# A change to a kernel

A Trainium2 kernel in Tile. Each change is traced through the code before it is run; then its result is given, and at the end why.

## The inputs

From the reference program:

~~~python
D_MODEL = 1024
BATCH = 1
SEQ = 512
DEPTH = 1
GRID_W = 64
CTX_LEN = 256
N_MIXERS = 4
EPS = 1e-6
N_MOD = 6
FNET_GROUPS = 4
FNET_GROUP_DIM = D_MODEL // FNET_GROUPS
NA_HEADS = 16
NA_HEAD_DIM = D_MODEL // NA_HEADS
NA_WIN_ROWS = 8
NA_WIN_COLS = 16
SG_CHUNK = 128
SG_GROUPS = 4
SG_DIM = D_MODEL
SG_GROUP_DIM = SG_DIM // SG_GROUPS
ATT_HEADS = 16
ATT_KV_HEADS = 4
ATT_GROUP = ATT_HEADS // ATT_KV_HEADS
ATT_HEAD_DIM = D_MODEL // ATT_HEADS
ATT_Q_BLOCK = 128
ROPE_THETA = 10000.0
FFN_DIM = 2816
FFN_CONV = 3
MIX_WIDTH = D_MODEL
RWKV_WIDTH = MIX_WIDTH // 2
POOL_WIDTH = MIX_WIDTH - RWKV_WIDTH
HEAD_SIZE = 64
N_HEADS = RWKV_WIDTH // HEAD_SIZE
D_DECAY_LORA = max(32, int(round(1.8 * RWKV_WIDTH ** 0.5 / 32)) * 32)
D_AAA_LORA = max(32, int(round(1.8 * RWKV_WIDTH ** 0.5 / 32)) * 32)
D_GATE_LORA = max(32, int(round(0.6 * RWKV_WIDTH ** 0.8 / 32)) * 32)
POOL_WINDOWS = (2, 4, 8, 16)
N_POOL_GROUPS = len(POOL_WINDOWS)
RWKV_COLS = sum(SPLIT_SIZES[:6])
def setup_inputs(seed=0):
    out = dict(first_inputs(seed))
    for name, value in second_inputs(seed + 1).items():
        if name != "x":
            out[name + "_2"] = value
    return out
def setup_inputs(seed=0):
    import zlib
    import numpy as np
    out = dict(_drawn_inputs(seed))
    spreads = {}
    factors = {'b_mod': 4.217,
     'g_norm_mix': 8.0,
     'g_norm_ffn': 7.515,
     'b_ffn_conv': 38.191,
     'w_lora_up_2': 7.835,
     'a0_2': 4.908,
     'ln_b_2': 8.0,
     'k_k_2': 3.08}
    for name, (base, spread) in spreads.items():
        noise = np.random.default_rng([zlib.crc32(name.encode()), seed]).standard_normal(out[name].shape)
        drawn = base * np.exp(spread * noise) if base else spread * noise
        out[name] = jnp.asarray(drawn.astype(out[name].dtype))
    for name, factor in factors.items():
        out[name] = (out[name] * factor).astype(out[name].dtype)
    return out
~~~

## The kernel

This version passes the check below. Parts that the changes do not touch are left out, as marked.

~~~python
import math
import numpy as np
import concourse.bass as bass
import concourse.tile as tile
from concourse import mybir
F32 = mybir.dt.float32
F32R = mybir.dt.float32r
F16 = mybir.dt.float16
AF = mybir.ActivationFunctionType
ALU = mybir.AluOpType
MULT, ADD, SUB = ALU.mult, ALU.add, ALU.subtract
P = 128
S = 512
D = 1024
KD = D // P
FF = 2816
NF = FF // P
THIRDS = ((0, 8), (8, 15), (15, 22))
NPAIR = 4
NCH = S // P
C0 = math.exp(-0.5)
FSCALE = 1.0 / math.sqrt(512.0 * 256.0)
_VEC = [
    ("c", 8), ("b_mod", 48), ("g_mix", 8), ("g_ffn", 8), ("cw0", 22), ("cw1", 22), ("cw2", 22), ("cb", 22),
    ("g_final", 8), ("n1", 8), ("nm", 8), ("n2", 8), ("nf", 8),
    ("mu_g0", 1), ("mu_g1", 1), ("mu_r", 4), ("mu_k", 4), ("mu_v", 4),
    ("w0", 4), ("a0", 4), ("k_k", 4), ("k_a", 4), ("r_k", 4), ("ln_w", 4), ("ln_b", 4), ("pool_scale", 4),
    ("eps", 1), ("gneps", 1), ("sgn", 1),
]
_OFF = {}
_n = 0
for _name, _w in _VEC:
    _OFF[_name] = (_n, _w)
    _n += _w
NV = _n
def _cols(v):
    return np.ascontiguousarray(np.reshape(v, (-1, P)).T)
def _blocks(w):
    k, m = w.shape
    return np.ascontiguousarray(w.reshape(k // P, P, m // P, P).transpose(2, 1, 0, 3)).reshape(m // P, P, k)
def _consts():
# ... lines 42 to 56 left out
    cnt = np.zeros((P, 64))
    for gi, win in enumerate((2, 4, 8, 16)):
        cnt[:, gi * 16:(gi + 1) * 16] = 1.0 / np.minimum(np.arange(1, 17), win)
    c32 = np.concatenate([ident, blk, strict, incl, cnt], axis=1).astype(f)
# ... lines 61 to 68 left out
_VP = np.concatenate([np.r_[j * P + 64:j * P + P, j * P:j * P + 64] for j in range(NPAIR)])
def _layout(inp):
# ... lines 71 to 80 left out
    def glu(g, u):
        return np.ascontiguousarray(np.stack([_blocks(g), _blocks(u)], axis=1))
    up = a["w_ffn_up"][0]
    out["gu0"] = glu(up[:, :FF], up[:, FF:])
    out["dn0"] = _blocks(a["w_ffn_down"][0])
    out["gu1"] = glu(a["ffn1_w_gate_2"][0], a["ffn1_w_up_2"][0])
    out["dn1"] = _blocks(a["ffn1_w_down_2"][0])
    out["gu2"] = glu(a["ffn2_w_gate_2"][0], a["ffn2_w_up_2"][0])
    out["dn2"] = _blocks(a["ffn2_w_down_2"][0])
    out["fnet"] = _blocks(a["w_fnet_out"][0])
    wo = a["w_out_2"][0]
# ... lines 92 to 107 left out
    vec = np.zeros((P, NV), f)
    def put(name, v):
        o, n = _OFF[name]
        vec[:, o:o + n] = _cols(v)
    put("c", a["c"][0])
    put("b_mod", a["b_mod"][0][mp])
    put("g_mix", a["g_norm_mix"][0])
    put("g_ffn", a["g_norm_ffn"][0])
    for t in range(3):
        put("cw%d" % t, a["w_ffn_conv"][0, t])
    put("cb", a["b_ffn_conv"][0])
    put("g_final", a["g_final"])
    put("n1", a["ffn1_norm_2"][0])
    put("nm", a["mix_norm_2"][0])
    put("n2", a["ffn2_norm_2"][0])
    put("nf", a["final_norm_2"])
    mu = a["mu_shift_2"][0]
    z = np.zeros(64, f)
    put("mu_g0", np.concatenate([mu[1536:1600], z]))
    put("mu_g1", np.concatenate([mu[1600:1696], z[:32]]))
    put("mu_r", mu[0:512])
    put("mu_k", mu[512:1024])
    put("mu_v", mu[1024:1536][_VP])
    for n in ("w0", "a0", "k_k", "k_a", "r_k", "pool_scale"):
        put(n, a[n + "_2"][0].reshape(-1))
    for n in ("ln_w", "ln_b"):
        put(n, a[n + "_2"][0][_VP])
    put("eps", np.full(P, 1e-6, f))
    put("gneps", np.full(P, 64e-5, f))
    sg = np.ones(P, f)
    sg[0] = -1.0
    put("sgn", sg)
    out["vec"] = vec
    out["lmat"], out["c32"], out["c16"] = _consts()
    return out
def _build(nc, tc, A, outT, tap=None):
    PSUM = bass.MemoryType.PSUM
    V, SC, G, PE = nc.vector, nc.scalar, nc.gpsimd, nc.tensor
    if tap is None:
        def tap(name, ap):
            pass
    def tt(out, a, b, op, eng=V):
        eng.tensor_tensor(out=out, in0=a, in1=b, op=op)
    def stt(out, a, s, b, op0, op1):
        V.scalar_tensor_tensor(out=out, in0=a, scalar=s, in1=b, op0=op0, op1=op1)
    def act(out, a, func, scale=1.0, bias=0.0):
        SC.activation(out=out, in_=a, func=func, scale=scale, bias=bias)
    def pool(name, bufs=1, space=None):
        cm = tc.tile_pool(name=name, bufs=bufs) if space is None else tc.tile_pool(name=name, bufs=bufs, space=space)
        return cm, cm.__enter__()
    pp_cm, pp = pool("pp")
    wp_cm, wp = pool("wp", 3)
    vec = pp.tile([P, NV], F32, name="vec")
    nc.sync.dma_start(out=vec, in_=A["vec"])
    def vc(name, j=0, n=1):
        o, w = _OFF[name]
        return vec[:, o + j:o + j + n]
    h = [pp.tile([P, S], F32, name=f"h{k}") for k in range(KD)]
    xh = [pp.tile([P, S], F32R, name=f"xh{k}") for k in range(KD)]
    xl = [pp.tile([P, S], F32R, name=f"xl{k}") for k in range(KD)]
    ones = pp.tile([P, P], F32, name="ones")
    V.memset(ones, 1.0)
    R1 = pp.tile([P, S], F32, name="R1")
    st_acc = pp.tile([P, S], F32, name="st_acc")
    st_last = pp.tile([P, S], F32, name="st_last")
    def wsplit(raw, n):
        wh = wp.tile([P, 1024], F32R, tag="wh", name="wh")
        SC.copy(wh[:, :n], raw[:, :n])
        wl = wp.tile([P, 1024], F32R, tag="wl", name="wl")
        tt(wl[:, :n], raw[:, :n], wh[:, :n].bitcast(F32), SUB)
        return wh, wl
    def wload(ap, n):
        raw = wp.tile([P, 1024], F32, tag="raw", name="raw")
        nc.sync.dma_start(out=raw[:, :n], in_=ap)
        return wsplit(raw, n)
    def gemm(ps, w, ks, rh, rl, first, last, k0=0):
        wh, wl = w
        n = len(ks)
        for i, k in enumerate(ks):
            cs = slice((k0 + i) * P, (k0 + i + 1) * P)
            f, l = first and i == 0, last and i == n - 1
            PE.matmul(ps, wh[:, cs], rh[k], start=f, stop=False)
            PE.matmul(ps, wh[:, cs], rl[k], start=False, stop=False)
            PE.matmul(ps, wl[:, cs], rh[k], start=False, stop=l)
    def split(k, src, scale):
        act(xh[k], src, AF.Copy, scale=scale)
        stt(xl[k], src, scale, xh[k].bitcast(F32), MULT, SUB)
    class Stat:
        def __init__(self, pool, name, acc=None, last=None, n=S, bufs=2, tag="st_sq"):
            self.pool, self.name, self.i, self.n, self.bufs, self.tag = pool, name, 0, n, bufs, tag
            self.acc = pool.tile([P, n], F32, name=name + "_acc") if acc is None else acc
            self.last = pool.tile([P, n], F32, name=name + "_last") if last is None else last
        def add(self, src, scale=1.0):
            if self.i == 0:
                act(self.acc, src, AF.Square, scale=scale)
            elif self.i == KD - 1:
                act(self.last, src, AF.Square, scale=scale)
            else:
                sq = self.pool.tile([P, self.n], F32, tag=self.tag, name="sq", bufs=self.bufs)
                act(sq, src, AF.Square, scale=scale)
                tt(self.acc, self.acc, sq, ADD, eng=G)
            self.i += 1
        def sums(self, ps):
            PE.matmul(ps, ones, self.acc, start=True, stop=False)
            PE.matmul(ps, ones, self.last, start=False, stop=True)
            return ps
    def rstd(ps, out, scale=1.0 / D):
        act(out, ps, AF.Sqrt, scale=scale, bias=vc("eps"))
        V.reciprocal(out=out, in_=out)
    cact = pp.tile([P, 8], F32, name="cact")
    act(cact, vc("c", 0, 8), AF.Silu)
    warm = pp.tile([P, 1], F32, name="warm")
    act(warm, vc("eps"), AF.Sqrt)
    def mod_steps(ci, out, on_pool, accp, rawt, tmpt, bank):
        acc = accp.tile([P, D], F32, tag="macc", name=f"macc{ci}", bufs=2 if ci < 5 else 1)
        for k in range(KD):
            raw = rawt()
            nc.sync.dma_start(out=raw, in_=A["w_mod"][ci, k])
            if k == 0:
                act(acc, raw, AF.Copy, scale=cact[:, 0:1])
            elif on_pool:
                t = tmpt()
                act(t, raw, AF.Copy, scale=cact[:, k:k + 1])
                tt(acc, acc, t, ADD, eng=G)
            else:
                stt(acc, raw, cact[:, k:k + 1], acc, MULT, ADD)
            yield
        for hh in range(2):
            pm = bank("pm").rearrange("p (j n) -> p j n", j=4)
            for j in range(4):
                cs = slice((hh * 4 + j) * P, (hh * 4 + j + 1) * P)
                PE.matmul(pm[:, j, 0:96], acc[:, cs], ones[:, 0:96], start=True, stop=True)
            tt(out[:, hh * 4:hh * 4 + 4], pm[:, :, 0], vc("b_mod", ci * 8 + hh * 4, 4), ADD)
        yield
    def run(gen):
        for _ in gen:
            pass
    dp_cm, dp = pool("dp")
    dh = [dp.tile([P, S], F32R, name=f"dh{k}") for k in range(KD)]
    dl_ = [dp.tile([P, S], F32R, name=f"dl{k}") for k in range(KD)]
    modt = [pp.tile([P, 8], F32, name=f"mod{i}") for i in range(6)]
    gt1, sc2, sh2, gt2 = modt[2:]
    gs2 = pp.tile([P, 8], F32, name="gs2")
    ps_cm, psp = pool("ps0", 1, PSUM)
    def mmb(name="mm"):
        return psp.tile([P, S], F32, tag="mm", name=name, bufs=7)
    def auxb(name="aux"):
        return psp.tile([P, S], F32, tag="aux", name=name, bufs=1)
    sp_cm, sp = pool("sp")
    xab = [sp.tile([P, D], F32, name=f"xab{i}") for i in range(4)]
    for i in (0, 2, 1, 3):
        nc.sync.dma_start(out=xab[i], in_=A["xab"][i])
    lm = sp.tile([P, 2, 1024], F32, name="lm")
    for i in range(2):
        nc.sync.dma_start(out=lm[:, i, :], in_=A["lmat"][i])
    ssq = sp.tile([P, 4], F32, name="ssq")
    rs = sp.tile([P, 4], F32, name="rs")
    rsg = sp.tile([P, 1], F32, name="rsg")
    xe = [sp.tile([P, D], F32, name=f"xe{i}") for i in range(2)]
    xeo = sp.tile([P, D], F32, name="xeo")
    xo = [xab[0], xab[1]]
    def tbt():
        return sp.tile([P, D], F32, tag="tb", name="tb", bufs=2)
    for i in range(2):
        for q in (i, 2 + i):
            junk = tbt()
            SC.activation(out=junk, in_=xab[q], func=AF.Square, accum_out=ssq[:, q:q + 1])
        act(rs[:, i:4:2], ssq[:, i:4:2], AF.Sqrt, scale=1.0 / D, bias=vc("eps"))
        V.reciprocal(out=rs[:, i:4:2], in_=rs[:, i:4:2])
# ... lines 277 to 279 left out
        if i == 0:
# ... lines 281 to 283 left out
            stt(xeo, xab[0], rs[:, 0:1], tb2, MULT, ADD)
        stt(xo[i], xab[i], rs[:, i:i + 1], tb, MULT, SUB)
    gs1 = sp.tile([P, 8], F32, name="gs1")
    cnt_raw = [0]
    def rawt():
        cnt_raw[0] += 1
        if cnt_raw[0] <= 16 and cnt_raw[0] % 5 in (0, 2, 4):
            return wp.tile([P, D], F32, tag="raw", name="mraw")
        return sp.tile([P, D], F32, tag="mraw", name="mraw", bufs=2)
    def mod_in(ci, on_pool):
        rt = (lambda: sp.tile([P, D], F32, tag="mrawp", name="mraw", bufs=2)) if on_pool else rawt
        return mod_steps(ci, modt[ci], on_pool, sp, rt, tbt, auxb)
    def mod_half(ci):
        run(mod_in(ci, False))
        stt(gs1[:, 4 * ci:4 * ci + 4], modt[ci][:, 0:4], 1.0, vc("g_mix", 4 * ci, 4), ADD, MULT)
    def ldft(ct):
        cs = slice(ct * P, (ct + 1) * P)
        ps = mmb("zps")
        for (a, b, l0) in ((0, 129, xe[0]), (129, 257, xeo)):
            PE.matmul(ps[:, a:b], l0[:, cs], lm[:, 0, a:b], start=True, stop=False)
            PE.matmul(ps[:, a:b], xe[1][:, cs], lm[:, 1, a:b], start=False, stop=True)
        PE.matmul(ps[:, 257:512], xo[0][:, cs], lm[:, 0, 257:512], start=True, stop=False)
        PE.matmul(ps[:, 257:512], xo[1][:, cs], lm[:, 1, 257:512], start=False, stop=True)
        return ps
    def zevac(ct, ps):
        z = sp.tile([P, S], F32, tag="Z", name="Z", bufs=4)
        act(z, ps, AF.Copy, scale=gs1[:, ct:ct + 1])
        stt(z[:, 0:1], modt[ct // 4][:, 4 + ct % 4:5 + ct % 4], 512.0 * FSCALE, z[:, 0:1], MULT, ADD)
        return z
    def ddft(ct, Z):
        t = ct % 2
        ps = mmb("gps")
        for u in range(2):
            PE.matmul(ps[:, 0:257], lm[:, u, 512 + t * P:512 + (t + 1) * P], Z[u][:, 0:257], start=u == 0, stop=u == 1)
# ... lines 318 to 320 left out
        gsn = sp.tile([P, 255], F32, tag="gsn", name="gsn", bufs=2)
        SC.copy(gsn, ps[:, 257:512])
        F = sp.tile([P, S], F32, tag="F", name="F", bufs=1)
        tt(F[:, 2:256:2], ps[:, 1:128], gsn[:, 0:127], SUB)
        tt(F[:, 510:256:-2], ps[:, 1:128], gsn[:, 0:127], ADD)
        tt(F[:, 1:256:2], ps[:, 129:257], gsn[:, 127:255], SUB)
        tt(F[:, 511:256:-2], ps[:, 129:257], gsn[:, 127:255], ADD)
        V.tensor_copy(F[:, 0:257:256], ps[:, 0:129:128])
        SC.copy(xh[ct], F)
        tt(xl[ct], F, xh[ct].bitcast(F32), SUB)
        tap(f"F{ct}", F)
    for hf in range(2):
        lps = [ldft(4 * hf + c) for c in range(4)]
        mod_half(hf)
        for g in (2 * hf, 2 * hf + 1):
            Z = [zevac(2 * g + t, lps[2 * (g % 2) + t]) for t in range(2)]
            for t in range(2):
                ddft(2 * g + t, Z)
    def later_pool():
        yield from mod_in(4, True)
    def later_dve():
        yield from mod_in(2, False)
        yield from mod_in(3, False)
        stt(gs2, sc2, 1.0, vc("g_ffn", 0, 8), ADD, MULT)
        yield
    lat = [later_pool(), later_dve()]
    def adv(*n):
        for g, c in zip(lat, n):
            for _ in range(c):
                next(g, None)
    for k in range(4):
        nc.sync.dma_start(out=h[k], in_=A["xT"][k])
    adv(0, 2)
    st = Stat(sp, "s1", st_acc, st_last, bufs=1)
    fps = []
    def fevac(m):
        stt(h[m], fps[m], gt1[:, m:m + 1], h[m], MULT, ADD)
        st.add(h[m])
    for m in range(KD):
        w = wload(A["fnet"][m], 1024)
        if m < 4:
            nc.sync.dma_start(out=h[m + 4], in_=A["xT"][m + 4])
        ps = mmb("fps")
        gemm(ps, w, range(KD), xh, xl, True, True)
        adv(1, 2)
        fps.append(ps)
        if m >= 4:
            fevac(m - 4)
    for m in range(4, KD):
        fevac(m)
    adv(99, 99)
    for m in range(KD):
        act(dh[m], h[m], AF.Copy, scale=gs2[:, m:m + 1])
        stt(dl_[m], h[m], gs2[:, m:m + 1], dh[m].bitcast(F32), MULT, SUB)
    sp_cm.__exit__(None, None, None)
    fp_cm, fp = pool("f0")
    Ra = fp.tile([P, S], F32, name="Ra")
    Rb = fp.tile([P, S], F32, name="Rb")
    def zmake():
        rstd(st.sums(auxb("s1")), Ra)
        for k in range(KD):
            zz = fp.tile([P, S], F32, tag="cv", name="zz", bufs=2)
            tt(zz, h[k], Ra, MULT)
            z2 = fp.tile([P, S], F32, tag="sl", name="z2", bufs=2)
            act(z2, zz, AF.Identity, scale=gs2[:, k:k + 1], bias=sh2[:, k:k + 1])
            SC.copy(xh[k], z2)
            tt(xl[k], z2, xh[k].bitcast(F32), SUB)
            tap(f"z{k}", z2)
    def ffn(fp, mmb, gu, dn, hidden, down_scale, post, late, first=None, halves=False):
        ring = {}
        def put(f, hm):
            hh = fp.tile([P, S], F32R, tag="hmh", name="hmh", bufs=11)
            SC.copy(hh, hm)
            hl = fp.tile([P, S], F32R, tag="hml", name="hml", bufs=11)
            tt(hl, hm, hh.bitcast(F32), SUB)
            ring[f] = (hh, hl)
        def emit_up(f):
            ws = [wload(A[gu][f, i], 1024) for i in range(2)]
            pss = [mmb(f"up{i}") for i in range(2)]
            if f == 0:
                for k in range(KD):
                    for i in range(2):
                        gemm(pss[i], ws[i], [k], xh, xl, k == 0, k == KD - 1, k0=k)
                late()
            else:
                for i in range(2):
                    gemm(pss[i], ws[i], range(KD), xh, xl, True, True)
            put(f, hidden(f, pss[0], pss[1]))
        nxt = 0 if first is None else first(put)
        for ti, (a, b) in enumerate(THIRDS):
            for f in range(nxt, min(b + 1, NF)):
                emit_up(f)
            nxt = min(b + 1, NF)
            lastt = ti == len(THIRDS) - 1
            for hv in range(2 if lastt and halves else 1):
                tok = slice(256 * hv, 256 * hv + 256) if lastt and halves else slice(0, S)
                rh = {f: ring[f][0][:, tok] for f in range(a, b)}
                rl = {f: ring[f][1][:, tok] for f in range(a, b)}
                for m in range(KD):
                    w = wload(A[dn][m, :, a * P:b * P], (b - a) * P)
                    ps = mmb("dps")[:, 0:tok.stop - tok.start]
                    gemm(ps, w, range(a, b), rh, rl, True, True)
                    stt(h[m][:, tok], ps, down_scale(m), h[m][:, tok], MULT, ADD)
                    if lastt:
                        post(m, tok)
    def conv_hidden(f, pg, pu):
        t = fp.tile([P, S], F32, tag="cv", name="cv", bufs=2)
        act(t, pg, AF.Identity, scale=vc("cw1", f), bias=vc("cb", f))
        stt(t[:, 1:S], pg[:, 0:S - 1], vc("cw0", f), t[:, 1:S], MULT, ADD)
        stt(t[:, 0:S - 1], pg[:, 1:S], vc("cw2", f), t[:, 0:S - 1], MULT, ADD)
        s = fp.tile([P, S], F32, tag="sl", name="sl", bufs=2)
        act(s, t, AF.Silu)
        hm = fp.tile([P, S], F32, tag="hm", name="hm", bufs=2)
        tt(hm, s, pu, MULT)
        next(mod5, None)
        return hm
    mod5 = mod_steps(5, gt2, False, fp, lambda: wp.tile([P, D], F32, tag="raw", name="mraw"), None, auxb)
    def first0(put):
        s2 = fp.tile([P, KD, 2], F32R, name="s2hl")
        SC.copy(s2[:, :, 0], sh2)
        tt(s2[:, :, 1], sh2, s2[:, :, 0].bitcast(F32), SUB)
        bsb = fp.tile([P, 4], F32, name="bsb")
        pss = {}
        bps = mmb("bps")
        for f in range(2):
            for i in range(2):
                w = wload(A["gu0"][f, i], 1024)
                j = 2 * f + i
                ps = pss[j] = mmb(f"fu{i}")
                gemm(ps, w, range(KD), dh, dl_, True, True)
                if j == 0:
                    zmake()
                for k in range(KD):
                    cs = slice(k * P, (k + 1) * P)
                    PE.matmul(bps[:, 4 * j:4 * j + 2], w[0][:, cs], s2[:, k, :], start=k == 0, stop=False)
                    PE.matmul(bps[:, 4 * j:4 * j + 2], w[1][:, cs], s2[:, k, :], start=False, stop=k == KD - 1)
        bv = bps[:, 0:16].rearrange("p (j n) -> p j n", n=4)
        b0 = fp.tile([P, 4], F32, name="b0")
        SC.copy(b0, bv[:, :, 0])
        tt(bsb, bv[:, :, 1], b0, ADD)
        for f in range(2):
            vv = []
            for i in range(2):
                t = fp.tile([P, S], F32, tag="uu", name="du", bufs=2)
                tt(t, pss[2 * f + i], Ra, MULT)
                act(t, t, AF.Identity, bias=bsb[:, 2 * f + i:2 * f + i + 1])
                vv.append(t)
            put(f, conv_hidden(f, vv[0], vv[1]))
        return 2
    gfn = fp.tile([P, 8], F32, name="gfn")
    tt(gfn, vc("g_final", 0, 8), vc("n1", 0, 8), MULT)
    sa, sb = Stat(fp, "s2a", st_acc, st_last), Stat(fp, "s2b")
    def post0(m, tok):
        split(m, h[m], gfn[:, m:m + 1])
        sa.add(h[m])
        sb.add(h[m], scale=vc("g_final", m))
    ffn(fp, mmb, "gu0", "dn0", conv_hidden, lambda m: gt2[:, m:m + 1], post0, None, first=first0)
    def late1():
        rstd(sa.sums(auxb("s2a")), Ra)
        tt(R1, Ra, Ra, MULT)
        tt(Rb, sb.sums(auxb("s2b")), R1, MULT)
        rstd(Rb, Rb)
        tt(R1, Ra, Rb, MULT)
        for k in range(KD):
            stt(h[k], h[k], vc("g_final", k), Ra, MULT, MULT)
            tap(f"x2_{k}", h[k])
    def glu_hidden(fp):
        def hidden(f, pg, pu):
            t = fp.tile([P, S], F32, tag="cv", name="cv", bufs=2)
            tt(t, pg, R1, MULT)
            s = fp.tile([P, S], F32, tag="sl", name="sl", bufs=2)
            act(s, t, AF.Silu)
            u = fp.tile([P, S], F32, tag="uu", name="uu", bufs=2)
            tt(u, pu, R1, MULT)
            hm = fp.tile([P, S], F32, tag="hm", name="hm", bufs=2)
            tt(hm, s, u, MULT, eng=G)
            return hm
        return hidden
    s3 = Stat(fp, "s3", st_acc, st_last)
    def post1(m, tok):
        split(m, h[m], vc("nm", m))
        s3.add(h[m])
        tap(f"x3_{m}", h[m])
    ffn(fp, mmb, "gu1", "dn1", glu_hidden(fp), lambda m: 0.5, post1, late1)
    fp_cm.__exit__(None, None, None)
    ps_cm.__exit__(None, None, None)
    dp_cm.__exit__(None, None, None)
    dr_cm = tc.tile_pool(name="dr", bufs=1, space=bass.MemoryType.DRAM)
    dr = dr_cm.__enter__()
    hres = [dr.tile([P, S], F32, name=f"hres{k}") for k in range(KD)]
    for k in range(KD):
        nc.gpsimd.dma_start(out=hres[k], in_=h[k])
    with tc.tile_pool(name="rk", bufs=1) as rk, tc.tile_pool(name="ps3", bufs=1, space=PSUM) as psp:
        c32 = rk.tile([P, 576], F32, name="c32")
        nc.gpsimd.dma_start(out=c32, in_=A["c32"])
        c16 = rk.tile([P, 1024], F16, name="c16")
        nc.gpsimd.dma_start(out=c16, in_=A["c16"])
        sm = rk.tile([P, 1536], F32, name="sm")
        nc.gpsimd.dma_start(out=sm, in_=A["small"])
# ... lines 520 to 523 left out
        om = rk.tile([P, 14], F32, name="om")
        o = _OFF["mu_g0"][0]
        V.tensor_scalar(out=om, in0=vec[:, o:o + 14], scalar1=-1.0, scalar2=1.0, op0=MULT, op1=ADD)
        nrk = rk.tile([P, 4], F32, name="nrk")
        V.tensor_scalar(out=nrk, in0=vc("r_k", 0, 4), scalar1=-1.0, scalar2=None, op0=MULT)
        omka = rk.tile([P, 4], F32, name="omka")
        V.tensor_scalar(out=omka, in0=vc("k_a", 0, 4), scalar1=-1.0, scalar2=1.0, op0=MULT, op1=ADD)
        Sb = [None] + [rk.tile([P, P], F32, name=f"S{i}") for i in (1, 2, 3)]
        for t in Sb[1:]:
            G.memset(t, 0.0)
        phis = [rk.tile([P, 2, P], F32, name="phi")]
        for t in phis:
            G.memset(t, 0.0)
        def T(tag, n=S, dt=F32, bufs=1):
            return rk.tile([P, n], dt, tag=tag, name=tag, bufs=bufs)
        def T4(tag, dt=F32, bufs=1):
            return rk.tile([P, NCH, P], dt, tag=tag, name=tag, bufs=bufs)
        def bank(tag):
            return psp.tile([P, S], F32, tag=tag, name=tag, bufs={"pj": 2, "mm": 4, "qq": 2}[tag])
        def ch(t):
            return t.rearrange("p (c n) -> p c n", c=NCH)
        def bc(m):
            return m.unsqueeze(1).to_broadcast([P, NCH, P])
        def mm4(ps, lhs, rhs):
            for c in range(NCH):
                PE.matmul(ps[:, c * P:(c + 1) * P], lhs(c), rhs(c), start=True, stop=True)
        def proj(mt):
            w = wload(A["win"][mt], 1024)
            ps = bank("pj")
            for k in range(KD):
                gemm(ps, w, [k], xh, xl, k == 0, k == KD - 1, k0=k)
                if k % 2:
                    yield
            return ps
        def shifted(mt, mi, tag, bufs=1):
# ... lines 559 to 570 left out
        def lora(base, rhs, j, tag):
            ps = bank(tag)
            PE.matmul(ps, sm[:, base + j * P:base + (j + 1) * P], rhs, start=True, stop=True)
            return ps
        R2 = rk.tile([P, S], F32, name="R2")
        L = {}
        prep, mid = {}, {}
        ys = [None] * 8
        def p_stage(j):
            if j == 0:
                L["g0"] = yield from shifted(0, 0, "g0")
                L["th"] = T("th")
                act(L["th"], L["g0"], AF.Tanh)
                L["sgm"] = yield from shifted(1, 1, "sgm")
                act(L["sgm"], L["sgm"], AF.Sigmoid)
            ps = lora(0, L["th"], j, "qq")
            sg = T("sg")
            act(sg, ps, AF.Sigmoid, bias=vc("w0", j))
# ... lines 589 to 593 left out
            for c in range(NCH):
                cs = slice(c * P, (c + 1) * P)
                V.tensor_tensor_scan(out=cum[:, cs], data0=ones, data1=sg[:, cs], initial=0.0, op0=MULT, op1=ADD)
            dl = T("dl", 528)[:, 0:516].rearrange("p (c n) -> p c n", c=NCH)
            cumc = ch(cum)
            tt(dl[:, :, 1:129], cumc, cumc[:, :, 63:64].to_broadcast([P, NCH, P]), SUB)
            V.tensor_scalar(out=dl[:, :, 0:1], in0=cumc[:, :, 63:64], scalar1=-1.0, scalar2=None, op0=MULT)
            gm = rk.tile([P, 4], F32, tag="gm", name="gm", bufs=2)
            tt(gm[:, 0:3], dl[:, 0:3, 128], cumc[:, 1:4, 63], ADD)
            act(gm[:, 0:3], gm[:, 0:3], AF.Exp, scale=-C0)
            em = rk.tile([P, NCH, P], F32, tag="sg", name="em")
            act(em, dl[:, :, 1:129], AF.Exp, scale=C0)
            ep = dl
            act(ep, dl, AF.Exp, scale=-C0)
            yield
            k = yield from shifted(2 + 3 * j, 6 + j, "k")
# ... lines 610 to 619 left out
            be = T("be")
            tt(be, kk, a, MULT, eng=G)
            tt(ch(be), ch(be), em, MULT, eng=G)
            kf = T("kf", bufs=2)
            act(kf, a, AF.Identity, scale=vc("k_a", j), bias=omka[:, j:j + 1])
            tt(kf, kf, k, MULT)
            ka = T("ka")
            tt(ch(ka), ch(kf), em, MULT, eng=G)
            al = kk
            tt(ch(al), ch(kk), ep[:, :, 0:128], MULT)
# ... lines 630 to 633 left out
            rkf = kf
            tt(rkf, r, kf, MULT, eng=G)
            yield
            v = yield from shifted(4 + 3 * j, 10 + j, "v", bufs=2)
            prep[j] = dict(al=al, be=be, ka=ka, rho=rho, rkf=rkf, v=v, gm=gm)
        def m_stage(j):
            d = prep[j]
            al, be, ka, rho, v, gm = d["al"], d["be"], d["ka"], d["rho"], d["v"], d["gm"]
            AR = rk.tile([P, NCH, 2, 2, P], F32, tag="AR", name="AR")
            for hh in range(2):
                q, z = slice(64 * hh, 64 * hh + 64), slice(64 - 64 * hh, 128 - 64 * hh)
                G.memset(AR[z, :, hh], 0.0)
                SC.copy(AR[q, :, hh, 0, :], ch(al)[q])
                SC.copy(AR[q, :, hh, 1, :], ch(rho)[q])
            AQ = rk.tile([P, NCH, 2, 2, P], F32, tag="AQ", name="AQ")
            BQ = rk.tile([P, NCH, 2, 2, P], F32, tag="BQ", name="BQ")
# ... lines 650 to 658 left out
            for hh in range(2):
# ... lines 660 to 662 left out
                tt(TT[hh], TT[hh], bc(id16), ADD)
                tt(AQ[:, :, hh, 0, :], AQ[:, :, hh, 0, :], bc(ident), ADD, eng=G)
            for hh in range(2):
                ps = bank("mm")
                mm4(ps, lambda c: TT[hh][:, c, :], lambda c: id16)
                Tm[hh] = T4(f"Tm{hh}", F16)
                SC.copy(Tm[hh], ch(ps))
            yield
            rh = [T4(f"rh{hh}") for hh in range(2)]
            vt, bt, kt = T("vt"), T("bt"), T("kt")
            def tokm(src, dst):
                ps = bank("mm")
                for c in range(NCH):
                    PE.transpose(ps[:, c * P:(c + 1) * P], src[:, c * P:(c + 1) * P], ident)
                if dst is not None:
                    SC.copy(dst, ps)
                else:
                    for hh in range(2):
                        q = slice(64 * hh, 64 * hh + 64)
                        SC.copy(rh[hh][:, :, q], ch(ps)[:, :, q])
            def gmat(hh):
                ps = bank("mm")
                mm4(ps, lambda c: BQ[:, c, hh, 0, :], lambda c: vt[:, c * P:(c + 1) * P])
                q = slice(64 - 64 * hh, 128 - 64 * hh)
                SC.mul(rh[hh][:, :, q], ch(ps)[:, :, q], -1.0)
# ... lines 688 to 727 left out
            X = [None, None]
# ... lines 729 to 748 left out
            rt = rk.tile([P, 3, P], F32, tag="rt", name="rt")
# ... lines 750 to 777 left out
            for hh in range(2):
                q = slice(64 * hh, 64 * hh + 64)
                tt(phi[q, :, q], ident[q, q].unsqueeze(1).to_broadcast([64, 2, 64]),
                   ps[q, 0:128].rearrange("p (c n) -> p c n", c=2), SUB)
            psi = rk.tile([P, 3, 64], F32, tag="psi", name="psi")
            for c in range(3):
# ... lines 784 to 786 left out
        def q_stage(j):
# ... lines 788 to 790 left out
            for c in range(3):
# ... lines 792 to 795 left out
                for hh in range(2):
                    q, z = slice(64 * hh, 64 * hh + 64), slice(64 - 64 * hh, 128 - 64 * hh)
                    if c == 0:
                        V.tensor_copy(Sb[1][q, z], psi[q, 0, :])
                    else:
                        stt(Sb[c + 1][q, z], ps[q, z], gm[q, c:c + 1], psi[q, c, :], MULT, ADD)
                PE.matmul(yps[:, c * P:(c + 1) * P], Sb[c + 1], rt[:, c, :], start=True, stop=True)
# ... lines 803 to 819 left out
            brk = rk.tile([P, P], F32, tag="brk", name="brk")
# ... lines 821 to 824 left out
            tt(bv, ps, d["v"], MULT)
            tt(y, y, bv, ADD, eng=G)
            yield
            ps = lora(1024, L["sgm"], j, "qq")
            yf = h[4 + j] if j < 3 else T("kk")
            tt(yf, y, ps, MULT)
            tap(f"yf{j}", yf)
            ys[j] = yf
            yield
        def pool_stage():
            wpl = wp.tile([P, 1024], F32, tag="raw", name="wpl")
            nc.sync.dma_start(out=wpl[:, 0:512], in_=A["wpool"])
            wpk = T("be")
            SC.copy(wpk, wpl[:, 0:512])
            for gi, win in enumerate((2, 4, 8, 16)):
                ps = yield from proj(14 + gi)
                cur = T("praw", 528)
# ... lines 842 to 846 left out
                while w < win:
                    nx = T("dl" if w in (1, 4) else "praw", 528)
                    G.memset(nx[:, 0:16], 0.0)
                    tt(nx[:, 16:528], cur[:, 16:528], cur[:, 16 - w:528 - w], ADD, eng=G)
                    cur = nx
                    w *= 2
# ... lines 853 to 866 left out
        def ysplit(k):
            src = ys[k]
            if k >= 4:
                yh[k], yl[k] = xh[k - 4], xl[k - 4]
            else:
                yh[k] = T(("be", "ka", "k", "praw")[k], (S, S, S, 528)[k], dt=F32R)[:, 0:S]
                yl[k] = T(("sg", "cum", "a", "psh")[k], dt=F32R)
            SC.copy(yh[k], src)
            tt(yl[k], src, yh[k].bitcast(F32), SUB)
            m = k - 4 if k >= 4 else k + 4
            nc.gpsimd.dma_start(out=h[m], in_=hres[m])
        yh, yl = {}, {}
        def wcat(parts):
            raw = wp.tile([P, 1024], F32, tag="raw", name="wraw")
            n = 0
            for ap, shape in parts:
                w = int(np.prod(shape))
                nc.sync.dma_start(out=raw[:, n:n + w].rearrange("p (m n) -> p m n", m=shape[0]), in_=ap)
                n += w
            return wsplit(raw, n)
        s4 = Stat(rk, "s4", st_acc, st_last, tag="rho")
        W = A["wout"]
        acc = {}
        def wout_stage():
            for m in range(6):
                w = wload(W[m], 1024)
                acc[m] = bank("mm" if m < 4 else "pj")
                for i, k in enumerate((4, 5, 6, 7, 0, 1, 2)):
                    gemm(acc[m], w, [k], yh, yl, i == 0, False, k0=k)
                    yield
        def wout_tail():
# ... lines 898 to 900 left out
            for m in (6, 7):
                acc[m] = bank("qq")
                gemm(acc[m], w, [4, 5, 6, 7], yh, yl, True, False, k0=4 * (m - 6))
            for m in range(KD):
                if m < 6:
                    gemm(acc[m], w3, [3], yh, yl, False, True, k0=m)
                else:
                    gemm(acc[m], w67, [0, 1, 2, 3], yh, yl, False, True, k0=4 * (m - 6))
                tt(h[m], h[m], acc[m], ADD)
                split(m, h[m], vc("n2", m))
                s4.add(h[m])
                tap(f"x4_{m}", h[m])
        def drive(main, *fill):
            fill = [[g, r, 0.0] for g, r in fill]
            for _ in main:
                for f in fill:
                    f[2] += f[1]
                    while f[2] >= 1.0 and f[0] is not None:
                        f[2] -= 1.0
                        if next(f[0], "end") == "end":
                            f[0] = None
            for f in fill:
                if f[0] is not None:
                    for _ in f[0]:
                        pass
        drive(p_stage(0))
        for j in range(NPAIR):
            fills = [(p_stage(j + 1) if j < 3 else pool_stage(), 0.6)]
            if j > 0:
                fills.insert(0, (q_stage(j - 1), 0.4))
# ... lines 931 to 937 left out
    fp_cm, fp = pool("f2")
    ps_cm, psp = pool("ps4", 8, PSUM)
    def mm2(name="mm"):
        return psp.tile([P, S], F32, tag="mm", name=name)
    def late2():
        rstd(s4.sums(mm2("s4")), R1)
    s5 = [Stat(fp, f"s5{i}", n=256) for i in range(2)]
    hn = [None] * KD
    R5 = [fp.tile([P, 256], F32, name=f"R5{i}") for i in range(2)]
    def post2(m, tok):
        hv = tok.start // 256
        if m == 0 and hv == 0:
            act(warm, warm, AF.Sqrt)
        s5[hv].add(h[m][:, tok])
        if m % 2:
            hn[m] = fp.tile([P, 256], F32, tag="hn", name="hn", bufs=4)
            act(hn[m], h[m][:, tok], AF.Copy, scale=vc("nf", m))
        if m == KD - 1:
            rstd(s5[hv].sums(mm2("s5")[:, 0:256]), R5[hv])
            for k in range(KD):
                ot = fp.tile([P, 256], F32, tag="ot", name="ot", bufs=8)
                if k % 2:
                    tt(ot, hn[k], R5[hv], MULT, eng=G)
                else:
                    stt(ot, h[k][:, tok], vc("nf", k), R5[hv], MULT, MULT)
                eng = nc.sync if k % 2 == 0 else nc.scalar
                eng.dma_start(out=outT[k][:, tok], in_=ot)
    ffn(fp, mm2, "gu2", "dn2", glu_hidden(fp), lambda m: 0.5, post2, late2, halves=True)
    ps_cm.__exit__(None, None, None)
    fp_cm.__exit__(None, None, None)
    wp_cm.__exit__(None, None, None)
    pp_cm.__exit__(None, None, None)
def kernel(**inputs):
    import concourse.bacc as bacc
    from concourse.bass_utils import run_bass_kernel_spmd
    arrays = _layout(inputs)
    nc = bacc.Bacc("TRN2", target_bir_lowering=False, num_devices=1)
    A = {k: nc.dram_tensor("in_" + k, v.shape, mybir.dt.from_np(v.dtype), kind="ExternalInput").ap()
         for k, v in arrays.items()}
    outT = nc.dram_tensor("out_0", (KD, P, S), F32, kind="ExternalOutput").ap()
    with tile.TileContext(nc) as tc:
        _build(nc, tc, A, outT)
    r = run_bass_kernel_spmd(nc, [{"in_" + k: v for k, v in arrays.items()}], core_ids=[0])
# ... lines 981 to 983 left out
~~~

## The check

Each version is built for the chip and then run in the instruction-level simulator with its race detector on. The run must end, and the outputs must be finite and agree with the reference within bounds. A version can fail by a data race, a semaphore race, a deadlock, NaN or inf, wrong values, a read of memory that it has not written, or a refusal by the build. The simulator fills memory that was never written with NaN and refuses most reads of bytes that still belong to an earlier tile. Tile gives a tile its slot at its first write; tiles of one tag take their slots in the order in which the code first writes them, while other ready work may be reordered; a deadlock over slots is found when the kernel is built. The race detector takes semaphore waits and drains, with what follows from them, as order. Queue order serves between TensorE's matmuls and transposes, except in the row-tile case below; on another engine it does not order a compute instruction's write after an earlier compute instruction's read, whatever the distance. It also counts as data races, when nothing orders them, two engines on one PSUM bank and 32-partition quadrant, reads included; two matmuls from different row tiles of one tiling mode into one bank and quadrant; and two Pool instructions in which different Q7 cores both read or both write the same 16 partitions, the cores being counted from each operand's start partition. A wait on an engine's compute instruction covers its earlier compute instructions. Most reads of SBUF or PSUM bytes last written under another tensor's name are refused, padding included.

## Change 1, to the kernel above

~~~diff
--- before.py
+++ after.py
@@ -15,7 +15,8 @@
 KD = D // P
 FF = 2816
 NF = FF // P
-THIRDS = ((0, 8), (8, 15), (15, 22))
+THIRDS = ((0, 6), (6, 12), (12, 17), (17, 22))
+RB = 8
 NPAIR = 4
 NCH = S // P
 C0 = math.exp(-0.5)
@@ -170,10 +171,14 @@
     R1 = pp.tile([P, S], F32, name="R1")
     st_acc = pp.tile([P, S], F32, name="st_acc")
     st_last = pp.tile([P, S], F32, name="st_last")
+    extra = [(None, 0), 0]
     def wsplit(raw, n):
-        wh = wp.tile([P, 1024], F32R, tag="wh", name="wh")
+        xp, per = extra[0]
+        extra[1] += 1
+        wpl = xp if xp is not None and extra[1] % (3 + per) >= 3 else wp
+        wh = wpl.tile([P, 1024], F32R, tag="wh", name="wh", bufs=3 if wpl is wp else per)
         SC.copy(wh[:, :n], raw[:, :n])
-        wl = wp.tile([P, 1024], F32R, tag="wl", name="wl")
+        wl = wpl.tile([P, 1024], F32R, tag="wl", name="wl", bufs=3 if wpl is wp else per)
         tt(wl[:, :n], raw[:, :n], wh[:, :n].bitcast(F32), SUB)
         return wh, wl
     def wload(ap, n):
@@ -243,8 +248,8 @@
         for _ in gen:
             pass
     dp_cm, dp = pool("dp")
-    dh = [dp.tile([P, S], F32R, name=f"dh{k}") for k in range(KD)]
-    dl_ = [dp.tile([P, S], F32R, name=f"dl{k}") for k in range(KD)]
+    tw = [[dp.tile([P, 2 * S], F32R, name=f"tw{j}{i}") for i in range(4)] for j in range(2)]
+    dh, dl_ = [[t[k // 2][:, (k % 2) * S:(k % 2 + 1) * S] for k in range(KD)] for t in tw]
     modt = [pp.tile([P, 8], F32, name=f"mod{i}") for i in range(6)]
     gt1, sc2, sh2, gt2 = modt[2:]
     gs2 = pp.tile([P, 8], F32, name="gs2")
@@ -375,7 +380,6 @@
     sp_cm.__exit__(None, None, None)
     fp_cm, fp = pool("f0")
     Ra = fp.tile([P, S], F32, name="Ra")
-    Rb = fp.tile([P, S], F32, name="Rb")
     def zmake():
         rstd(st.sums(auxb("s1")), Ra)
         for k in range(KD):
@@ -386,17 +390,82 @@
             SC.copy(xh[k], z2)
             tt(xl[k], z2, xh[k].bitcast(F32), SUB)
             tap(f"z{k}", z2)
-    def ffn(fp, mmb, gu, dn, hidden, down_scale, post, late, first=None, halves=False):
+    H0, H1 = slice(0, 256), slice(256, 512)
+    def combos(fp, th, tl):
+        for i in range(4):
+            lo, hi = [fp.tile([P, S], F32, tag="uu", name="xs", bufs=2) for _ in range(2)]
+            for t, k in ((lo, i), (hi, i + 4)):
+                tt(t, xh[k].bitcast(F32), xl[k].bitcast(F32), ADD, eng=G)
+            tm = fp.tile([P, 4, 256], F32, tag="sa", name="tm", bufs=1)
+            tt(tm[:, 0], lo[:, H1], lo[:, H0], SUB, eng=G)
+            tt(tm[:, 2], hi[:, H1], lo[:, H1], SUB, eng=G)
+            tt(tm[:, 1], hi[:, H1], tm[:, 0], SUB, eng=G)
+            tt(tm[:, 3], hi[:, H0], tm[:, 1], SUB, eng=G)
+            tm = tm.rearrange("p a b -> p (a b)")
+            SC.copy(th[i], tm)
+            tt(tl[i], tm, th[i].bitcast(F32), SUB)
+    def up_seven(fp, mmb, ap, th, tl):
+        rg, ru = [wp.tile([P, 1024], F32, tag="raw", name="raw") for _ in range(2)]
+        for i, r in enumerate((rg, ru)):
+            nc.sync.dma_start(out=r, in_=ap[i])
+        c0, c1 = slice(0, 512), slice(512, 1024)
+        sa = fp.tile([P, 1024], F32, tag="sa", name="sa", bufs=1)
+        sb = fp.tile([P, 1024], F32, tag="sb", name="sb", bufs=1)
+        wa = wsplit(rg, 1024)
+        tt(sa[:, c0], rg[:, c0], ru[:, c0], SUB)
+        tt(sb[:, c0], ru[:, c0], ru[:, c1], ADD)
+        tt(sa[:, c1], sb[:, c0], rg[:, c0], SUB)
+        tt(sb[:, c1], rg[:, c1], sa[:, c1], SUB)
+        ws = wsplit(sa, 1024)
+        wq = wsplit(sb, 1024)
+        wu = wsplit(ru[:, c1], 512)
+        a, b, c, d = [mmb(n)[:, H0] for n in ("pa", "pb", "pc", "pd")]
+        def prod(ps, w, half, rh, rl, first):
+            for i in range(4):
+                cs = slice(half * 512 + i * P, half * 512 + (i + 1) * P)
+                PE.matmul(ps, w[0][:, cs], rh(i), start=first and i == 0, stop=False, skip_group_check=True)
+                PE.matmul(ps, w[0][:, cs], rl(i), start=False, stop=False, skip_group_check=True)
+                PE.matmul(ps, w[1][:, cs], rh(i), start=False, stop=i == 3, skip_group_check=True)
+        def x(k0, hv):
+            return lambda i: xh[k0 + i][:, hv], lambda i: xl[k0 + i][:, hv]
+        def tx(j):
+            cs = slice(256 * j, 256 * j + 256)
+            return lambda i: th[i][:, cs], lambda i: tl[i][:, cs]
+        vw = fp.tile([P, S], F32, tag="vw", name="vw", bufs=1)
+        gt = fp.tile([P, S], F32, tag="cv", name="gt", bufs=2)
+        ut = fp.tile([P, S], F32, tag="uu", name="ut", bufs=2)
+        prod(a, wa, 0, *x(0, H0), True)
+        SC.copy(vw[:, H0], a)
+        prod(b, ws, 1, *tx(1), True)
+        tt(vw[:, H0], vw[:, H0], b, ADD)
+        prod(c, ws, 0, *tx(2), True)
+        tt(vw[:, H1], vw[:, H0], c, ADD)
+        prod(d, wq, 0, *tx(0), True)
+        tt(ut[:, H1], vw[:, H1], d, ADD)
+        prod(a, wa, 1, *x(4, H0), False)
+        SC.copy(gt[:, H0], a)
+        prod(c, wu, 0, *tx(3), False)
+        tt(ut[:, H0], vw[:, H0], c, ADD)
+        prod(d, wq, 1, *x(4, H1), False)
+        tt(gt[:, H1], vw[:, H0], d, ADD)
+        return gt, ut
+    def ffn(fp, mmb, gu, dn, hidden, down_scale, post, late, first=None, halves=False, nconv=2, tw=None, wx=1):
         ring = {}
+        extra[0] = (fp, wx)
         def put(f, hm):
-            hh = fp.tile([P, S], F32R, tag="hmh", name="hmh", bufs=11)
+            hh = fp.tile([P, S], F32R, tag="hmh", name="hmh", bufs=RB)
             SC.copy(hh, hm)
-            hl = fp.tile([P, S], F32R, tag="hml", name="hml", bufs=11)
+            hl = fp.tile([P, S], F32R, tag="hml", name="hml", bufs=RB)
             tt(hl, hm, hh.bitcast(F32), SUB)
             ring[f] = (hh, hl)
         def emit_up(f):
+            if f >= nconv:
+                put(f, hidden(f, *up_seven(fp, mmb, A[gu][f], *tw), True))
+                return
             ws = [wload(A[gu][f, i], 1024) for i in range(2)]
             pss = [mmb(f"up{i}") for i in range(2)]
+            if f == nconv - 1:
+                combos(fp, *tw)
             if f == 0:
                 for k in range(KD):
                     for i in range(2):
@@ -423,15 +492,17 @@
                     stt(h[m][:, tok], ps, down_scale(m), h[m][:, tok], MULT, ADD)
                     if lastt:
                         post(m, tok)
-    def conv_hidden(f, pg, pu):
-        t = fp.tile([P, S], F32, tag="cv", name="cv", bufs=2)
+        extra[0] = (None, 0)
+    def conv_hidden(f, pg, pu, seven=False):
+        t = fp.tile([P, S], F32, tag="cw", name="cv", bufs=1)
         act(t, pg, AF.Identity, scale=vc("cw1", f), bias=vc("cb", f))
         stt(t[:, 1:S], pg[:, 0:S - 1], vc("cw0", f), t[:, 1:S], MULT, ADD)
         stt(t[:, 0:S - 1], pg[:, 1:S], vc("cw2", f), t[:, 0:S - 1], MULT, ADD)
         s = fp.tile([P, S], F32, tag="sl", name="sl", bufs=2)
         act(s, t, AF.Silu)
         hm = fp.tile([P, S], F32, tag="hm", name="hm", bufs=2)
-        tt(hm, s, pu, MULT)
+        tt(hm, s, pu, MULT, eng=G if seven else V)
+        next(mod5, None)
         next(mod5, None)
         return hm
     mod5 = mod_steps(5, gt2, False, fp, lambda: wp.tile([P, D], F32, tag="raw", name="mraw"), None, auxb)
@@ -474,10 +545,11 @@
         split(m, h[m], gfn[:, m:m + 1])
         sa.add(h[m])
         sb.add(h[m], scale=vc("g_final", m))
-    ffn(fp, mmb, "gu0", "dn0", conv_hidden, lambda m: gt2[:, m:m + 1], post0, None, first=first0)
+    ffn(fp, mmb, "gu0", "dn0", conv_hidden, lambda m: gt2[:, m:m + 1], post0, None, first=first0, nconv=4, tw=tw)
     def late1():
         rstd(sa.sums(auxb("s2a")), Ra)
         tt(R1, Ra, Ra, MULT)
+        Rb = fp.tile([P, S], F32, tag="cw", name="Rb", bufs=1)
         tt(Rb, sb.sums(auxb("s2b")), R1, MULT)
         rstd(Rb, Rb)
         tt(R1, Ra, Rb, MULT)
@@ -485,13 +557,13 @@
             stt(h[k], h[k], vc("g_final", k), Ra, MULT, MULT)
             tap(f"x2_{k}", h[k])
     def glu_hidden(fp):
-        def hidden(f, pg, pu):
-            t = fp.tile([P, S], F32, tag="cv", name="cv", bufs=2)
+        def hidden(f, pg, pu, seven=False):
+            t = pg if seven else fp.tile([P, S], F32, tag="cv", name="cv", bufs=2)
             tt(t, pg, R1, MULT)
             s = fp.tile([P, S], F32, tag="sl", name="sl", bufs=2)
             act(s, t, AF.Silu)
-            u = fp.tile([P, S], F32, tag="uu", name="uu", bufs=2)
-            tt(u, pu, R1, MULT)
+            u = pu if seven else fp.tile([P, S], F32, tag="uu", name="uu", bufs=2)
+            tt(u, pu, R1, MULT, eng=G if seven else V)
             hm = fp.tile([P, S], F32, tag="hm", name="hm", bufs=2)
             tt(hm, s, u, MULT, eng=G)
             return hm
@@ -501,7 +573,7 @@
         split(m, h[m], vc("nm", m))
         s3.add(h[m])
         tap(f"x3_{m}", h[m])
-    ffn(fp, mmb, "gu1", "dn1", glu_hidden(fp), lambda m: 0.5, post1, late1)
+    ffn(fp, mmb, "gu1", "dn1", glu_hidden(fp), lambda m: 0.5, post1, late1, tw=tw)
     fp_cm.__exit__(None, None, None)
     ps_cm.__exit__(None, None, None)
     dp_cm.__exit__(None, None, None)
@@ -954,15 +1026,17 @@
             act(hn[m], h[m][:, tok], AF.Copy, scale=vc("nf", m))
         if m == KD - 1:
             rstd(s5[hv].sums(mm2("s5")[:, 0:256]), R5[hv])
+            ob = [fp.tile([P, 1024], F32, tag=t, name="ob", bufs=1) for t in ("sa", "sb")]
             for k in range(KD):
-                ot = fp.tile([P, 256], F32, tag="ot", name="ot", bufs=8)
+                ot = ob[k // 4][:, k % 4 * 256:k % 4 * 256 + 256]
                 if k % 2:
                     tt(ot, hn[k], R5[hv], MULT, eng=G)
                 else:
                     stt(ot, h[k][:, tok], vc("nf", k), R5[hv], MULT, MULT)
                 eng = nc.sync if k % 2 == 0 else nc.scalar
                 eng.dma_start(out=outT[k][:, tok], in_=ot)
-    ffn(fp, mm2, "gu2", "dn2", glu_hidden(fp), lambda m: 0.5, post2, late2, halves=True)
+    ffn(fp, mm2, "gu2", "dn2", glu_hidden(fp), lambda m: 0.5, post2, late2, halves=True,
+        tw=[[fp.tile([P, 2 * S], F32R, name=f"tw{j}{i}") for i in range(4)] for j in range(2)])
     ps_cm.__exit__(None, None, None)
     fp_cm.__exit__(None, None, None)
     wp_cm.__exit__(None, None, None)
~~~

### Trace

1. The diff in order.
- `THIRDS` becomes four ranges; `RB = 8` replaces 11 in tags `hmh`, `hml`.
- `wsplit` may take `wh`/`wl` from the `fp` pool, by a counter.
- `dh`, `dl_` become 512-column views of eight `tw` tiles `[P, 1024]`.
- `Rb` moves to tag `cw`, created in `late1`.
- `combos` and `up_seven` are new: tags `sa`, `sb`, `vw`, `uu`, `cv`, four `mm` banks.
- `ffn` gets `nconv`, `tw`, `wx`; `emit_up` branches.
- `conv_hidden` uses tag `cw`, two `next(mod5)`, and Pool for the last product when `seven`; `glu_hidden` works in place when `seven`.
- `post2` writes slices of two `ob` tiles.

2. Ring. Third 0 emits f up to `min(b + 1, NF)` = 7, so f 0..6 are live, seven tiles in eight slots. Third 1 emits 7..12: 7 takes the eighth slot, and 8 waits for tile 0, whose last reader is the down gemm already written before it. Live set 6..12 is seven. Third 2 emits 13..17 (12..17 live), and the last 18..21. The ranges join at 6, 12, 17, 22 and cover all 22; the down load is 768 or 640 columns, within 1024. Eight slots suffice.

3. Is `gt2` written before the first down product reads it? `mod_steps` needs nine `next` calls: eight for k, the ninth runs the matmuls and the add. Conv calls for f 0..6 give 14, and the ninth falls in f = 4. The write precedes `down_scale(m)` in code. Closed.

4. `wsplit` slots. With `wx` = 1, `extra[1] % 4 >= 3` sends one call in four to `fp` (one slot), three to `wp` (three slots). `up_seven` holds `wa, ws, wq, wu` together. Four consecutive counts hit all four residues, so the four land in three `wp` slots and one `fp` slot whatever the phase. Could the last wait on the first? No: each waits only for tiles of earlier calls, whose matmuls are written earlier. `rg` and `ru` use two of three raw slots; they are released by splits and subtractions that depend only on that. `mod5` raws come after. No cycle.

5. The algebra, with G0, G1, U0, U1 the weight halves and lo0, lo1, hi0, hi1 the token halves.
- `sa[c0]` = G0−U0 = S3; `sb[c0]` = U0+U1 = S1; `sa[c1]` = S1−G0 = S2; `sb[c1]` = G1−S2 = S4.
- `tm0` = lo1−lo0 = T1; `tm2` = hi1−lo1 = T3; `tm1` = hi1−T1 = T2; `tm3` = hi0−T2 = −T4.
- a = G0·lo0, so `vw[H0]` = P1, then + S2·T2 (`ws` half 1, `tx(1)`) = U2.
- c = S3·T3, `vw[H1]` = U3. d = S1·T1, `ut[H1]` = U3+P5, expanding to U0·lo1+U1·hi1.
- a + G1·hi0 gives `gt[H0]`. c + U1·(hi0−T2) gives `ut[H0]` = U2+P7−U1·T4, the second row's first half. d + S4·hi1 gives `gt[H1]` = U2+P5+P3.
These are the seven-product identities; signs agree. `wu` is split over 512 columns and read only with half 0, columns 0..511, all written.

6. PSUM bits. Each of a, b, c, d starts with `start=True` on i = 0 in its own bank (a `[P, S]` F32 tile is 2 KiB). The second `prod` passes `first=False`, so it adds to elements with their bits set. No other `start` touches those banks between. The Trainium skill's PSUM page says a synchronised read of a partial sum inside a group is allowed; `SC.copy(vw[:, H0], a)` and the V adds are accesses Tile orders against the later writes to a, c, d. `stop` on i = 3 followed by more matmuls has no hardware effect, as that page says of `last_mm`; the group check is told to skip. Each V add has one PSUM input. `up_seven` needs four banks of seven or eight.

7. `combos`. Pool reads `xh`, `xl`, SBUF only, from partition 0, so each core stays on its own partitions. `lo` and `hi` fill the two `uu` slots; the next i waits for the previous `tm` arithmetic, written earlier. `tm` is 4096 bytes, matching tag `sa`. `th[i]`/`tl[i]` get all 1024 columns before any `tx` read. For gu0 this happens at f = 3, overwriting `dh`, `dl_` storage: their last readers are the `first0` gemms, earlier in code and on the same tile names. For gu1 it runs at f = 1, before `post1` splits `xh` anew; `dp` is still open. gu2 makes its own `tw`. The last up product, f = 21, precedes the last third's down and so precedes `post0`/`post1` rewriting `xh`.

8. Who writes `xh` before `combos`? `zmake` for gu0, `post0` for gu1, `wout_tail`'s `split` for gu2. In gu0 f 0,1 come from `first0`, 2,3 are plain, 4..21 seven; in gu1 and gu2, 0 and 1 plain.

9. Hidden functions. With `seven`, `pg`, `pu` are SBUF tiles, so the Pool products `tt(hm, s, pu, MULT, eng=G ...)` and `tt(u, pu, R1, ...)` touch no PSUM. With PSUM operands V is kept, and `first0` passes the default. In-place products use identical access patterns. `cv`, `uu` have two slots, released by the hidden of the earlier f. `Rb` in tag `cw` takes the slot after the f = 21 conv tile, and is fully written by `tt(Rb, ...)` before `rstd`.

10. `post2`: each `ob` is filled by four 256-column writes, each sent by its own DMA. The second half's `ob` waits for those DMAs; nothing earlier depends on the second half. Index `k % 4 * 256` ends at 1024.

11. Space in bytes during f0, tiles rounded to 32.
- `pp`: vec 249×4 → 1024; 24×2048 = 49152; ones 512; three of 2048 = 6144; small 288: 57120.
- `wp`: 9×4096 = 36864. `dp`: 32768. Running 126752.
- `fp`: Ra 2048; cv, sl, uu, hm 16384; hmh, hml 32768; sa, sb 8192; vw, cw 4096; wh, wl 8192; macc 4096; s2b pair 4096; st_sq 4096; small 160: 84128.
Sum 210880. The Trainium skill's SBUF page leaves about 208 KiB (224 − 16). It fits by about 1,900 bytes. In f2 there is no `dp`, `macc`, `Ra` or `cw`, while `tw` adds 32768, so it is smaller.

12. Precision. Tokens t and t+256 mix, and gu1 mixes them before R1, so a large token's rounding leaks into its partner. Sums stay in fp32 and both operands are split into high and low parts, so the growth is a small factor over fp32 rounding, larger only for a pair of very unequal tokens. The exact bound of the check is not printed.

13. Weighing: no fault was found. The riskiest new access is the resumed accumulation in a, c and d after a read; `start=first and i == 0` with private banks closes it. Residual doubts are the margin of about 1,900 bytes, the builder's taking of the resumed group, and the tolerance. The forecast is a pass.

Verdict before the run: it passes the check (chance of passing: 82 in 100).

### Result

The version passed the check.

## Why change 1 passed

A near version read memory that it had not written, or went out of bounds:

~~~text
RuntimeError: Attempt to read data for sbuf tensor mod5_112 (id: 50) accessed memory that's uninitialized
~~~

From that version to this one:

~~~diff
--- before.py
+++ after.py
@@ -504,4 +504,5 @@
         tt(hm, s, pu, MULT, eng=G if seven else V)
         next(mod5, None)
+        next(mod5, None)
         return hm
     mod5 = mod_steps(5, gt2, False, fp, lambda: wp.tile([P, D], F32, tag="raw", name="mraw"), None, auxb)
~~~

The easiest place to break was `gt2`, which is `modt[5]`. `mod_steps(5, gt2, ...)` writes it only on its ninth `next`: eight yields follow the eight k loads, and the ninth call runs the matmuls and the `b_mod` add. Those calls come only from `conv_hidden`.

With the old `THIRDS`, the first down pass followed f 0..8, so one `next(mod5, None)` per f gave exactly nine. The new first range `(0, 6)` emits f 0..6, seven calls. One step each leaves the generator two short when `down_scale(m)` reads `gt2[:, m:m + 1]`.

The near version is that state: its only difference is one `next(mod5, None)` fewer, and its message names `mod5_112`, the name `f"mod{i}"` gives at i = 5, as uninitialized. The second `next` in this change gives 14 calls, with the ninth in f = 4, before the first down product.

The rule is the check's refusal of unwritten reads; the count comes from the code.

The rest holds on the printed lines: seven live ring tiles at most against `RB = 8`, product signs that agree, private banks for the resumed groups, and an f0 total of 210880 bytes under about 212,800.

The trace in hindsight. The forecast was right. Step 3 decided the point on which the near version fell: nine calls needed, 14 given, the ninth in f = 4; recounted, all three hold. Step 2's seven live tiles in eight slots and step 11's sum, with about 1,900 bytes spare, also recount. Step 4 has one false sentence: the `mod5` raws do not come after `rg` and `ru`. Two calls per f load all eight of them in f 0..3, before the first `up_seven` at f = 4, and the call in f = 4 loads none; the finding of no cycle still holds.

The result settles step 13's three doubts for the build and the simulator: the space margin, the builder taking the resumed group, and the tolerance. It does not show how the resumed accumulation behaves on a chip (not run); there step 6 rests on the PSUM page. No step rested on left-out lines; step 8's `wout_tail` split is printed.

To carry over. When a change shortens the loop that advances a generator between other work, count the `next` calls made before the first reader of the generator's output against the yields it needs.
